# A change to a kernel

A Trainium2 kernel in raw Bass. Each change is traced through the code before it is run; then its result is given, and at the end why.

## The inputs

From the reference program:

~~~python
D_MODEL = 1024
BATCH = 1
SEQ = 512
DEPTH = 2
GRID_W = 64
CTX_LEN = 256
BRANCH = 256
MIX_WIDTH = 4 * BRANCH
CONV_K = 3
ATT_HEADS = 4
ATT_KV_HEADS = 2
HEAD_DIM = 64
ROPE_THETA = 10000.0
Q_BLOCK = 128
HG_HEADS = 4
HG_DK = BRANCH // HG_HEADS
HG_DV = BRANCH // HG_HEADS
HG_CHUNK = 64
FN_GROUPS = 4
FN_DIM = BRANCH // FN_GROUPS
EPS = 1e-6
IN_SPLITS = (256, 256, 256, 256,
             256, 128, 128, 256,
             256, 256, 256, 256, 256,
             256, 256)
IN_COLS = 3584
DEPTH_2 = 1
MEM_LEN = 256
ATTN_HEADS = 8
ATTN_KV_HEADS = 2
ATTN_HEAD_DIM = 64
ATTN_GROUP = ATTN_HEADS // ATTN_KV_HEADS
WINDOW = 128
ATTN_BLOCK = 128
DN_HEADS = 4
DN_HEAD_K = 128
DN_HEAD_V = 128
DN_CONV = 5
DN_CHUNK = 64
N_DIRS = 2
CROSS_HEADS = 4
CROSS_HEAD_DIM = D_MODEL // CROSS_HEADS
D_FF = -(-8 * D_MODEL // (3 * 256)) * 256
ATTN_WIDTH = ATTN_HEADS * ATTN_HEAD_DIM
DN_WIDTH = DN_HEADS * DN_HEAD_V
MIX_WIDTH_2 = ATTN_WIDTH + DN_WIDTH
_drawn_inputs = setup_inputs
def setup_inputs(seed=0):
    out = dict(first_inputs(seed))
    for name, value in second_inputs(seed + 1).items():
        if name != "x":
            out[name + "_2"] = value
    return out
def setup_inputs(seed=0):
    import zlib
    import numpy as np
    out = dict(_drawn_inputs(seed))
    spreads = {}
    factors = {'ctx': 6.41,
     'q_norm_g': 8.0,
     'k_norm_g': 8.0,
     'hgrn_lb': 4.22,
     'hgrn_norm_g': 2.711,
     'g_dn_out_2': 4.08,
     'attn_sink_2': 41.129,
     'g_mix_post_2': 3.407,
     'g_cross_pre_2': 4.478,
     'g_mem_2': 2.889,
     'g_cross_post_2': 12.92,
     'g_ffn_pre_2': 10.842,
     'g_ffn_post_2': 22.671}
    for name, (base, spread) in spreads.items():
        noise = np.random.default_rng([zlib.crc32(name.encode()), seed]).standard_normal(out[name].shape)
        drawn = base * np.exp(spread * noise) if base else spread * noise
        out[name] = __import__('jax').numpy.asarray(drawn.astype(out[name].dtype))
    for name, factor in factors.items():
        out[name] = (out[name] * factor).astype(out[name].dtype)
    return out
~~~

## The kernel

This version passes the check below. Parts that the changes do not touch are left out, as marked.

~~~python
from contextlib import ExitStack
import numpy as np
import concourse.bass as bass
from concourse import mybir
F32 = mybir.dt.float32
F32R = mybir.dt.float32r
I32 = mybir.dt.int32
ALU = mybir.AluOpType
ACT = mybir.ActivationFunctionType
AX = mybir.AxisListType
P = 128
D = 1024
# ... lines 13 to 15 left out
CH = 128
NCH, NLAT = TOK // CH, LAT // CH
EPS = 1e-6
DEPTH = 2
HD = 64
RING = 5
CHUNK = KT * P
HG_LEVELS = 6
# ... lines 24 to 31 left out
N_MOD = 3 * KT
MOD_FIRST = 2 * KT
N_GATE = N_MOD - MOD_FIRST
FOURIER_CHUNKS = {0: NLAT // 2 + 1, 1: NLAT // 2}
def chunk_plan():
    at, plan = 0, {}
# ... lines 38 to 63 left out
    at, out = 0, {}
# ... lines 65 to 68 left out
CONST_COLS, N_CONST = table([("ident", P), ("ones", P), ("pick", 2), ("pad", 62), ("ones_head", P), ("rot_pair", P), ("cos", LAT), ("sin", LAT),
# ... lines 70 to 80 left out
    at, plan = 0, {}
# ... lines 82 to 88 left out
def order(back, with_latent=True):
# ... lines 90 to 92 left out
def build(nc, tokens, mem, positions, weights, const_d, const2_d, par_d, out):
    with ExitStack() as ctx:
        def sb(name, shape, dt=F32):
            return ctx.enter_context(nc.sbuf_tensor(name, shape, dt))
        def sem(name):
            return ctx.enter_context(nc.semaphore(name))
# ... lines 99 to 118 left out
        wide_ps = ctx.enter_context(nc.psum_tensor("wide_ps", [P, 2, 1024], F32))
        pair_ps = ctx.enter_context(nc.psum_tensor("pair_ps", [P, 1024], F32))
        duo_ps = ctx.enter_context(nc.psum_tensor("duo_ps", [P, 1024], F32))
        xn_t = xn[:, :].rearrange("p (k t) -> p k t", k=KT)
        cst = {n: const[:, a:b] for n, (a, b) in CONST_COLS.items()}
# ... lines 124 to 127 left out
        row_max, neg_max, row_sum, row_inv = (small[:, 168 + 8 * n:176 + 8 * n] for n in range(4))
# ... lines 129 to 171 left out
        at_s, at_max, at_exp, at_p, at_pt_ps, at_pt, at_o_ps, at_out = (
            sem(n) for n in ("at_s", "at_max", "at_exp", "at_p", "at_pt_ps", "at_pt", "at_o_ps", "at_out"))
# ... lines 174 to 197 left out
        def keys_of(c):
            return (0, TOK) if c < NLAT else (LAT, TOK)
        ATT0 = {0: 0, 1: len(att_pairs(0))}
        ATT_TURNS = [3 if c < NLAT else 1 for ly in range(DEPTH) for _, c in att_pairs(ly)]
        TURN0 = [sum(ATT_TURNS[0:p]) for p in range(len(ATT_TURNS) + 1)]
        level_count = lambda ly, j, l, d: ((2 * ly + j) * HG_LEVELS + l) * 2 + d + 1
        qk_square, qk_root, qk_turned = root, qe_2[:, :], state_flat
        SILU_TILES = list(HQ) + [t + j for t in (HZ, AZ, FZ, CZ) for j in range(2)]
        def qk_tiles(ly):
            return [(AQ, width(ly, AQ)), (AQ + 1, width(ly, AQ)), (AK, TOK)]
        def hg_order(d):
# ... lines 209 to 214 stand in the diff
        ft_buf = xn[:, 2 * TOK:2 * TOK + 12 * 2 * P].rearrange("p (t f) -> p t f", f=2 * P)
        def ft_groups(ly):
            return [(s, j, 2 * g) for s in (0, 1)[:2 - ly] for j in range(2) for g in range((NLAT, 2)[s] // 2)]
        ft_units = lambda ly: [(s, j) for s in (0, 1)[:2 - ly] for j in range(2)]
        FT_GROUP0 = {0: 0, 1: len(ft_groups(0))}
        ft_group_count = lambda s, j: (2, 4, 5, 6)[2 * s + j]
        ft_bank = lambda s, j: (duo_ps, pair_ps)[s][:, 512 * j:512 * j + 512]
        ft_group_bank = lambda g: (pair_ps[:, :], wide_ps[:, 1, :])[g % 4 // 2][:, 512 * (g % 2):512 * (g % 2) + 512]
# ... lines 223 to 226 left out
        mod_ps = [duo_ps[:, 512 + 2 * N_MOD * ly:512 + 2 * N_MOD * (ly + 1)] for ly in range(DEPTH)]
        def mod_row_ps(ly, b):
            if ly == 0 and b < 4:
                return wide_ps[:, b % 2, 0:2 * P]
            if ly == 0 and b < KT:
                return pair_ps[:, 512 * (b % 2):512 * (b % 2) + 2 * P]
            return duo_ps[:, 768:1024]
        first_mod_ps = lambda b: duo_ps[:, 512 * (1 - b % 2):512 * (1 - b % 2) + 2 * MOD_FIRST]
# ... lines 235 to 262 left out
        tile_2 = place(22 * LAT).rearrange("p (n t) -> p n t", t=LAT)
# ... lines 264 to 310 left out
        row_max2, neg_max2, row_sum2, row_inv2, sink_e = (small[:, 212 + 4 * n:216 + 4 * n] for n in range(5))
# ... lines 312 to 359 left out
        WIN = [(i, c) for i in range(4) for c in range(NLAT)]
        win_bank = lambda n, r: wide_ps[:, n % 2, 512 * r:512 * r + 512]
        win_turned = pair_ps[:, :].rearrange("p (r t) -> p r t", r=2)
        win_stat = lambda v, n: v[:, 2 * (n % 2):2 * (n % 2) + 2]
        CROSS = [(hd, c) for hd in range(4) for c in range(NLAT)]
        def window_keys(c):
            a, b = max(c - 1, 0), min(c + 2, NLAT)
            return a * P, b * P, (a - c + 1) * P, (b - c + 1) * P
# ... lines 368 to 374 left out
        w_s, w_max, w_exp, w_p, w_pt_ps, w_pt, w_o_ps, w_out_s = (
            sem(n) for n in ("w_s", "w_max", "w_exp", "w_p", "w_pt_ps", "w_pt", "w_o_ps", "w_out"))
# ... lines 377 to 395 left out
        def _(sp):
# ... lines 397 to 412 left out
            with sp.Fori(0, turns) as turn:
                for s in range(RING):
                    sp.wait_ge(chunk_used, turn * RING + (lead - RING + s + 1))
                    sp.dma_start(ring[:, s, :], weights[turn * RING + (lead + s)]).then_inc(landed[s], 16)
# ... lines 417 to 425 left out
        def _(pool):
            def link(ins):
                pool_count[0] += 1
                ins.then_inc(pool_chain, 1)
                pool.wait_ge(pool_chain, pool_count[0])
# ... lines 431 to 449 left out
            def split_mix(ly):
# ... lines 451 to 456 left out
                pool.wait_ge(at_out, ATT0[ly] + len(att_pairs(ly)) // 2)
# ... lines 458 to 506 left out
            for n, c in enumerate(DN_CHUNKS):
                for d in range(2):
                    qk = dn_qk(dn_unit(d, chunk_at(d, c)))
                    pool.tensor_tensor(qk, qk, cst2[f"tri{d}"].unsqueeze(1).broadcast_to([P, 4, CH]), ALU.mult).then_inc(dn_qk_ready, 1)
# ... lines 511 to 520 left out
            pool.wait_ge(w_out_s, len(WIN))
# ... lines 522 to 535 left out
        def _(act):
            act_count = [0]
            def link(ins):
                act_count[0] += 1
                ins.then_inc(act_chain, 1)
                act.wait_ge(act_chain, act_count[0])
# ... lines 542 to 549 left out
            def inverse_root(dst, src, scale, done):
                logs_and_exps()
                link(act.activation(dst, src, ACT.Ln, bias=eps[:, 0:1], scale=scale))
                act.activation(dst, dst, ACT.Exp, scale=-0.5).then_inc(done, 1)
# ... lines 554 to 577 left out
            def evacuate(stage, tile, chunks, w, dst, func=ACT.Copy, rows=P, bank=None, at=0):
# ... lines 579 to 583 left out
                act.activation(dst, wide_ps[0:rows, g % 2 if bank is None else bank, at:at + w], func).then_inc(evacuated, 1)
# ... lines 585 to 606 left out
            def modulate(ly):
                for k in range(KT):
                    act.wait_ge(mod_ready, (2 * (k + 1), 2 * KT + 2)[ly])
                    act.wait_ge(scaled, 8 * ly + k + 1)
                    for s, (a, b) in enumerate(pieces(TOK)):
                        act.activation(xn_t[:, k, a:b], xn_t[:, k, a:b], ACT.Identity, bias=mod[:, ly, k, s:s + 1],
                                       scale=mod_scale[:, ly, k, s:s + 1]).then_inc(xn_ready, 1)
# ... lines 614 to 618 left out
            def lower_bounds():
                act.wait_ge(lb_ready, 1)
                act.activation(lb, lb_e, other(ACT.Sigmoid)).then_inc(lb_ready, 1)
                act.activation(lb_rest, lb_e, other(ACT.Sigmoid), scale=-1.0).then_inc(lb_ready, 1)
            def gates(ly, j, d):
                f, k, one = hg_f(d), hg_k(j, d), slice(2 * d + j, 2 * d + j + 1)
                ins = act.activation(f, k, other(ACT.Sigmoid))
                if ly == 0:
                    act.activation(k, k, ACT.Sigmoid, scale=-1.0).then_inc(hg_gate, 1)
# ... lines 628 to 631 left out
                act.activation(k, k, ACT.Copy, scale=lb_rest[:, one]).then_inc(hg_gate, 1)
# ... lines 633 to 660 left out
            def values_by_token(ly, j):
# ... lines 662 to 664 left out
                act.activation(hg_v, duo_ps[:, 0:TOK].rearrange("p (c f) -> p c f", c=NCH), ACT.Copy).then_inc(vt_ready, 1)
# ... lines 666 to 695 left out
            def attention_exps(ly, n):
                p, (a, b) = ATT0[ly] + n, keys_of(att_pairs(ly)[n][1])
                for r in range(2):
                    m = 2 * p + r
                    act.wait_ge(at_max, m + 1)
                    act.activation(pair_probs(p)[:, r * (b - a):(r + 1) * (b - a)], wide_ps[:, r, a:b], ACT.Exp,
                                   bias=neg_max[:, m % 4:m % 4 + 1], scale=HD ** -0.5,
                                   accum_out=row_sum[:, m % 4:m % 4 + 1]).then_inc(at_exp, 1)
            def attention(ly):
                act.wait_ge(vt_ps, 3 * ly + 3)
                act.activation(v_tok, pair_ps[:, 0:TOK].rearrange("p (c f) -> p c f", c=NCH), ACT.Copy).then_inc(vt_ready, 1)
# ... lines 707 to 723 stand in the diff
                if p >= 2:
                    act.wait_ge(at_o_ps, p - 1)
                act.activation(pair_probs_t(p)[:, 512 * q:512 * q + 512], turn_bank(g), ACT.Copy).then_inc(at_pt, 1)
            def fourier_copy(ly, g):
                act.wait_ge(ft_a_ps, FT_GROUP0[ly] + g + 1)
# ... lines 729 to 733 left out
            def output(ly):
                act.wait_ge(mod_ready, 2 * KT + 3)
                for n in range(KT):
# ... lines 737 to 753 left out
                    for s, (a, b) in enumerate(pieces(w)):
                        ins = act.activation(resid[:, n % 2, a:b], wide_ps[:, g % 2, a:b], ACT.Copy,
                                             scale=mod[:, ly, 2 * KT + n, s:s + 1])
# ... lines 757 to 860 left out
            def first_gate_steps():
                act.wait_ge(gate_step, G_SUM)
                logs_and_exps()
                act.activation(beta, ab[:, :, 8:16], ACT.Exp, scale=-1.0).then_inc(gate_step, 1)
                link(act.activation(g_soft, g_tok, ACT.Abs))
                link(act.activation(g_soft, g_soft, ACT.Exp, scale=-1.0))
                act.activation(g_soft, g_soft, ACT.Ln, bias=1.0).then_inc(gate_step, 1)
                act.activation(a_exp, prm["a_log"], ACT.Exp).then_inc(gate_step, 1)
            weight_leads("proj_2", 1)
            evacuate("ab_2", 0, PLAN["ab_2"] + 1, LAT, ab_rows, rows=32)
            for t in range(22):
# ... lines 872 to 875 left out
                if t == CUM_TILE + 1:
                    act.wait_ge(gate_step, G_CUM)
                    logs_and_exps()
                    act.activation(g_exp, g_neg, ACT.Exp, scale=-1.0).then_inc(gate_step, 1)
# ... lines 880 to 882 left out
                if 0 <= q < 12:
                    act.wait_ge(cv_sum, q + 1)
                    act.activation(tile_2[:, DQ2 + q, :], conv_y[q % 2], other(ACT.Silu)).then_inc(cv_ready, 1)
                n = t - DQ2 - 3
                if 0 <= n < 8:
# ... lines 888 to 890 left out
                    act.activation(l2_square[:, n % 2, :], tile_2[:, DQ2 + n, :], ACT.Square).then_inc(l2_sq, 1)
# ... lines 892 to 898 left out
            act.activation(v_tok[:, 0:NLAT, :], duo_ps[:, 0:LAT].rearrange("p (c f) -> p c f", c=NLAT), ACT.Copy).then_inc(v2_ready, 1)
            def window_transposed(n):
                a, b, _, _ = window_keys(WIN[n][1])
                act.wait_ge(w_pt_ps, n + 1)
                if n >= 2:
                    act.wait_ge(w_o_ps, n - 1)
                act.activation(probs_t(n)[:, 0:2 * (b - a)].rearrange("p (r t) -> p r t", r=2), win_turned[:, :, 0:b - a],
                               ACT.Copy).then_inc(w_pt, 1)
            for n in range(len(WIN) + 2):
# ... lines 908 to 911 left out
                a, b, _, _ = window_keys(WIN[n][1])
                act.wait_ge(w_max, n + 1)
                for r in range(2):
                    p = probs(n)[:, r * (b - a):(r + 1) * (b - a)]
                    one = slice(2 * (n % 2) + r, 2 * (n % 2) + r + 1)
                    act.activation(p, p, ACT.Exp, bias=neg_max2[:, one], accum_out=row_sum2[:, one]).then_inc(w_exp, 1)
                act.activation(win_stat(sink_e, n), win_stat(sink_e, n), ACT.Exp).then_inc(w_exp, 1)
# ... lines 919 to 924 left out
            for n, c in enumerate(DN_CHUNKS):
                for d in range(2):
# ... lines 927 to 936 left out
                    if c != chunk_at(d, 0):
                        if d and n >= 2:
                            act.wait_ge(dn_qg, DN_GROWN[n - 2])
                        act.activation(q_grow(0, c) if d == 0 else dn_grow(n), ps, ACT.Exp).then_inc(dn_grown, 1)
                    act.activation(s_decay[:, c, 4 * d:4 * d + 4], ps[:, :, last], ACT.Exp).then_inc(dn_g_used, 1)
                    act.wait_ge(act_chain, done)
                    act.activation(e, e, ACT.Exp, scale=-1.0).then_inc(dn_e_ready, 1)
# ... lines 944 to 951 left out
            for v in (tri_across, tri_straight):
                act.activation(v, zero[:, 0:1].broadcast_to([P, 2048]), ACT.Copy).then_inc(tri_placed, 1)
            for n in range(2):
                act.wait_ge(dn_p_ps, n + 1)
                act.activation(dn_corner(n), dn_bank(6 + n), ACT.Copy, scale=-1.0).then_inc(dn_p, 1)
# ... lines 957 to 985 left out
            def gained_leads(n, gain, before, stage):
                weight_leads(stage, 2)
                for k in range(KT):
                    act.wait_ge(x_ready, before + k + 1)
                    act.activation(as_r(lead_tile(k)[:, 0:LAT]), x_2[:, k, :], ACT.Copy, scale=prm[gain][:, k:k + 1]).then_inc(norm_lead, 1)
# ... lines 991 to 996 left out
            for m in range(len(CROSS) + 2):
# ... lines 998 to 1002 left out
                if m < len(CROSS):
                    one = slice(m % 4, m % 4 + 1)
# ... lines 1005 to 1007 left out
                    act.activation(probs(m)[:, 0:CTX], quad(m)[:, 0:CTX], ACT.Exp, bias=neg_max2[:, one],
                                   scale=256 ** -0.5, accum_out=row_sum2[:, one]).then_inc(c_exp, 1)
            closed("co", N_CROSS_POST, 1, "gu")
            gained_leads(N_FFN_PRE, "g_ffn_pre", KT, "gu")
            for t in range(44):
                if t:
                    leads_after("gu", t, "down")
                if t % 2 == 0:
                    act.wait_ge(evacuated, EVAC["gu"] + t + 1)
                    act.activation(tile_2[:, t // 2, :], tile_2[:, t // 2, :], other(ACT.Silu)).then_inc(ffn_gate, 1)
# ... lines 1018 to 1025 left out
            for i, (a, b) in enumerate(TOKEN_HALVES):
                act.wait_ge(last_half, i + 1)
                act.activation(y_2[:, KT - 1, a:b], wide_ps[:, g % 2, 512 * i:512 * i + b - a], ACT.Copy).then_inc(evacuated, 1)
# ... lines 1029 to 1035 left out
        def _(dve):
            dve_count = [0]
            def link(ins):
                dve_count[0] += 1
                ins.then_inc(dve_chain, 1)
                dve.wait_ge(dve_chain, dve_count[0])
            def modulation(ly):
                dve.wait_ge(mod_turned, len(MOD_BLOCKS))
                bias = prm["b_mod"][:, ly * N_MOD:(ly + 1) * N_MOD].unsqueeze(2).broadcast_to([P, N_MOD, 2])
                dve.tensor_tensor(mod[:, ly], mod_ps[ly].rearrange("p (n s) -> p n s", s=2), bias, ALU.add).then_inc(mod_ready, 1)
# ... lines 1046 to 1049 left out
            def first_modulation(b):
                dve.wait_ge(mod_turned, b + 1)
                bias = prm["b_mod"][:, b:b + KT + 1:KT].unsqueeze(2).broadcast_to([P, 2, 2])
                dve.tensor_tensor(mod[:, 0, b:b + KT + 1:KT], first_mod_ps(b).rearrange("p (n s) -> p n s", s=2)[:, b:b + KT + 1:KT], bias, ALU.add).then_inc(mod_ready, 1)
                dve.wait_ge(mod_ready, 2 * b + 1)
                dve.scalar_tensor_tensor(out=mod_scale[:, 0, b], in0=mod[:, 0, KT + b], scalar=1.0,
                                         in1=prm["norm_g"][:, b:b + 1].broadcast_to([P, 2]), op0=ALU.add, op1=ALU.mult).then_inc(mod_ready, 1)
            def first_gates():
                dve.wait_ge(mod_turned, len(MOD_BLOCKS))
                bias = prm["b_mod"][:, MOD_FIRST:N_MOD].unsqueeze(2).broadcast_to([P, N_GATE, 2])
# ... lines 1060 to 1081 left out
            def level(ly, j, l):
                w, b = width(ly, HQ[0]), 1 << l
                cols = 32 * len(chunk_list(ly))
                for d in range(2):
# ... lines 1086 to 1107 left out
                    dve.tensor_tensor(k, k, first(f, mine).broadcast_to([P, TOK // (2 * b), b]), ALU.mult).then_inc(lev_ready, 1)
# ... lines 1109 to 1125 left out
            def diagonal(ly, j):
# ... lines 1127 to 1129 left out
                dve.tensor_tensor(v, duo_ps[:, 0:w], v, ALU.mult).then_inc(hg_t, 1)
            def hgrn_out(ly, j):
# ... lines 1132 to 1135 left out
                o = proj[:, HI[j], 0:w].rearrange("p (c a t) -> p c a t", a=2, t=HD)
                ps = pair_ps[:, :].rearrange("p (a x) -> p a x", a=2)[:, :, 0:w // 2].rearrange("p a (c t) -> p c a t", t=HD)
# ... lines 1138 to 1147 left out
            def queries_keys(ly):
                for n, (t, w) in enumerate(qk_tiles(ly)):
# ... lines 1150 to 1155 left out
                    link(dve.tensor_tensor(qk_turned[:, 0:LAT], duo_ps[:, 0:LAT], cst["sin"], ALU.mult))
                    link(dve.tensor_tensor(x[:, 0:LAT], x[:, 0:LAT], cst["cos"], ALU.mult))
                    dve.tensor_tensor(x[:, 0:LAT], x[:, 0:LAT], qk_turned[:, 0:LAT], ALU.add).then_inc(qk_ready, 1)
            def attention_max(ly, n):
                p, (a, b) = ATT0[ly] + n, keys_of(att_pairs(ly)[n][1])
                for r in range(2):
                    m = 2 * p + r
                    one = slice(m % 4, m % 4 + 1)
                    dve.wait_ge(at_s, p + 1)
                    link(dve.tensor_reduce(row_max[:, one], wide_ps[:, r, a:b], AX.X, ALU.max))
                    dve.tensor_scalar(neg_max[:, one], row_max[:, one], -HD ** -0.5, None, ALU.mult).then_inc(at_max, 1)
            def attention(ly):
                pairs = att_pairs(ly)
# ... lines 1169 to 1182 stand in the diff
                        fourier_gate(ly, *ft_units(ly)[n - 1])
                    if n >= 3:
# ... lines 1185 to 1191 stand in the diff
                dve.wait_ge(ft_free, 4 * ly + 2 * s + j + 1)
                dve.tensor_tensor(fz, ft_sums(s, j), fz, ALU.mult).then_inc(ft_out, 1)
            def fourier(ly):
                for s, j in ft_units(ly):
                    h, y, t = ft_half(s), ft_bank(s, j), ft_sums(s, j)
                    back = bass.AP(tensor=t.tensor, offset=t.offset + 2 * h - 1, ap=[t.ap[0], [-1, h - 1]])
# ... lines 1198 to 1249 left out
            for ly in range(DEPTH):
# ... lines 1251 to 1289 left out
                dve.wait_ge(at_out, ATT0[ly] + len(att_pairs(ly)))
# ... lines 1291 to 1308 left out
            def half_turn():
# ... lines 1310 to 1312 left out
                turn = 2 * np.pi
# ... lines 1314 to 1358 left out
            dve.tensor_tensor(g_tok, ab[:, :, 0:8], prm["dt_bias"].unsqueeze(1).broadcast_to([P, NLAT, 8]), ALU.add).then_inc(gate_step, 1)
            dve.wait_ge(rope_table, 1)
            for n in range(5):
# ... lines 1362 to 1369 left out
                if n == 2:
                    dve.wait_ge(gate_step, G_CUM_PS)
                    for d in range(2):
                        dve.tensor_scalar(g_neg[:, :, 4 * d:4 * d + 4], duo_ps[:, 16 * d:16 * d + 16].rearrange("p (c n) -> p c n", c=NLAT),
# ... lines 1374 to 1377 left out
            for q in range(12):
                x, y = tile_2[:, DQ2 + q, :], conv_y[q % 2]
# ... lines 1380 to 1396 left out
            for n in range(len(WIN) + 4):
                if n < len(WIN):
                    i, c = WIN[n]
                    a, b, ma, mb = window_keys(c)
# ... lines 1401 to 1403 left out
                    for r in range(2):
                        one = slice(2 * (n % 2) + r, 2 * (n % 2) + r + 1)
                        link(dve.tensor_tensor_reduce(probs(n)[:, r * (b - a):(r + 1) * (b - a)], win_bank(n, r)[:, 0:b - a],
                                                      cst2["window"][:, ma:mb], HD ** -0.5, sinks[:, i, r:r + 1], ALU.add, ALU.max,
                                                      row_max2[:, one]))
                    link(dve.tensor_scalar(win_stat(neg_max2, n), win_stat(row_max2, n), -1.0, None, ALU.mult))
# ... lines 1410 to 1428 stand in the diff
                for d in range(2):
                    u = dn_unit(d, chunk_at(d, c))
                    last = CH - 1 if d == 0 else 0
                    kk, kq, e = by_head(dn_bank(2 + n % 2)), by_head(dn_bank(4 + n % 2)), dn_e(n, d)
                    dve.wait_ge(dn_kq_ps, n + 1)
                    dve.wait_ge(dn_e_ready, 2 * n + d + 1)
# ... lines 1435 to 1444 left out
            def squares_solved():
                dve.wait_ge(tri_placed, TRI_COPIED)
                dve.wait_ge(tri_turned, TRI_TURNED)
                link(dve.tensor_tensor(tri_pack, tri_pack, cst2["strict"].unsqueeze(1).broadcast_to([P, SQ, SQ]), ALU.mult))
                link(dve.transpose(tri_solve, tri_pack.rearrange("p m c -> p c m")))
                link(dve.memset(o_flat[:, 1024:2048:SQ + 1], 1.0))
                for j in range(1, SQ - 1):
# ... lines 1452 to 1454 left out
                    link(dve.tensor_tensor(tmp, tri_solve[:, j, j + 1:SQ].unsqueeze(1).broadcast_to([P, j, left]),
                                           tri_solve[:, 0:j, j:j + 1].broadcast_to([P, j, left]), ALU.mult))
                    link(dve.tensor_tensor(rows, rows, tmp, ALU.add))
                for n, (to, frm) in enumerate(((tri_across, tri_solve.rearrange("p c r -> p r c")), (tri_straight, tri_solve))):
                    dve.wait_ge(tri_placed, TRI_COPIED + n + 1)
                    for g, run in enumerate(SQUARE):
                        at = SQ * (g % 2)
                        dve.transpose(to[run].rearrange("p (m t) -> p t m", t=HD)[:, at:at + SQ, :], frm[run]).then_inc(tri_turned, 1)
            def half_masked(p):
                d = p % 2
                mask = cst2[f"inv{d}"].unsqueeze(1).broadcast_to([P, 8, HD])
# ... lines 1466 to 1587 left out
            for m in range(len(CROSS) + 4):
                if m < len(CROSS):
                    one = slice(m % 4, m % 4 + 1)
                    dve.wait_ge(c_s, m + 1)
                    link(dve.tensor_reduce(row_max2[:, one], quad(m)[:, 0:CTX], AX.X, ALU.max))
                    dve.tensor_scalar(neg_max2[:, one], row_max2[:, one], -256 ** -0.5, None, ALU.mult).then_inc(c_max, 1)
                if 1 <= m <= len(CROSS):
                    n = m - 1
                    one = slice(n % 4, n % 4 + 1)
                    dve.wait_ge(c_exp, n + 1)
                    link(dve.reciprocal(row_inv2[:, one], row_sum2[:, one]))
                    dve.tensor_scalar(probs(n)[:, 0:CTX], probs(n)[:, 0:CTX], row_inv2[:, one], None, ALU.mult).then_inc(c_p, 1)
                if m >= 4:
# ... lines 1601 to 1603 left out
                    dve.tensor_copy(o_c[:, 2 * hd:2 * hd + 2, c * CH:(c + 1) * CH],
                                    duo_ps[:, 512 * (n % 2):512 * (n % 2) + 256].rearrange("p (e t) -> p e t", e=2)).then_inc(c_out, 1)
# ... lines 1606 to 1608 left out
            for t in range(22):
# ... lines 1610 to 1615 left out
                dve.tensor_tensor(tile_2[:, t, :], tile_2[:, t, :], up_2[t % 2], ALU.mult).then_inc(ffn_ready, 1)
# ... lines 1617 to 1629 left out
        def _(pe):
# ... lines 1631 to 1699 left out
            def last_close(half):
# ... lines 1701 to 1705 left out
                pe.matmul(ps, cst["ones"], squares(N_FFN_POST)[:, 1, a:b], start=False, stop=True).then_inc(sq_used, 1)
# ... lines 1707 to 1810 left out
            def scores(ly, j, l, d):
# ... lines 1812 to 1821 left out
                for c in chunk_list(ly):
                    for a, tokens_half in enumerate(HALF):
                        for r, rows in enumerate(HALF):
                            last = pe.matmul(score_bank(d, r)[tokens_half, 32 * c:32 * c + 32], hg_k(j, d)[rows, chunk_cols(c, a)],
                                             halves(hg_q(d)[rows, chunk_cols(c, a)], 1 << l)[:, :, 1 - d, :], start=True, stop=True,
                                             skip_group_check=True)
# ... lines 1828 to 1837 left out
            def carried(ly, j):
# ... lines 1839 to 1847 left out
                for a in range(2):
                    last = pe.matmul(out_bank(a)[:, 0:64], zero[0:1, :], cst["cos"][0:1, 0:64], start=False, stop=True,
                                     skip_group_check=True)
# ... lines 1851 to 1903 left out
            def query_key_sums(ly, tile):
# ... lines 1905 to 1907 left out
                if 1 <= n <= 3:
# ... lines 1909 to 1911 left out
                        pe.wait_ge(qk_ready, m)
                    pe.matmul(duo_ps[:, 0:LAT], cst["rot_pair"], proj[:, qk_tiles(ly)[n - 1][0], 0:LAT], start=True, stop=True).then_inc(qk_rot, 1)
                if n <= 2:
                    t, w = qk_tiles(ly)[n]
                    m = 3 * ly + n
                    pe.wait_ge(qk_sq, m + 1)
                    for a, b in pieces(w):
                        last = pe.matmul(pair_ps[:, a:b], cst["ones_head"], qk_square[:, a:b], start=True, stop=True)
                    last.then_inc(qk_ms, 1)
            def attention_scores(ly, n):
                i, c = att_pairs(ly)[n]
                for a, b in ([(0, LAT)] if c < NLAT else []) + [(LAT, TOK)]:
                    for r in range(2):
                        rows = slice(64 * r, 64 * r + 64)
                        last = pe.matmul(wide_ps[:, r, a:b], proj[rows, AQ + i, c * CH:(c + 1) * CH],
                                         proj[rows, AK, a:b], start=True, stop=True)
# ... lines 1928 to 1935 stand in the diff
                    if n == 1:
                        pe.wait_ge(ft_free, (4, 6)[ly])
# ... lines 1938 to 1952 stand in the diff
                        if n >= 4:
                            pe.wait_ge(at_out, p - 3)
                        for t in range((b - a) // P):
                            for r in range(2):
                                at = r * (b - a) + t * P
                                last = pe.matmul(duo_ps[64 * r:64 * r + 64, 512 * (p % 2):512 * (p % 2) + CH],
                                                 v_tok[:, a // P + t, 64 * r:64 * r + 64], pair_probs_t(p - 2)[:, at:at + P],
                                                 start=t == 0, stop=t == (b - a) // P - 1, skip_group_check=True)
                        last.then_inc(at_o_ps, 1)
            def fourier(ly):
                chunk = PLAN[f"dft{ly}"]
                first = FT_GROUP0[ly]
                for g, (s, j, t0) in enumerate(ft_groups(ly)):
# ... lines 1966 to 1968 left out
                    for e in range(2):
                        last = pe.matmul(ft_group_bank(g)[:, 2 * P * e:2 * P * e + 2 * P],
                                         proj[:, FU + j, lo + (t0 + e) * P:lo + (t0 + e + 1) * P], cst["dft_ch"], start=True, stop=True)
# ... lines 1972 to 1974 left out
                for s in (0, 1)[:2 - ly]:
                    n_t, h = (NLAT, 2)[s], ft_half(s)
                    for j in range(2):
                        pe.wait_ge(ft_a, first + ft_group_count(s, j))
                        for tt in range(n_t):
# ... lines 1980 to 1982 left out
                            pe.matmul(ft_bank(s, j)[:, 0:h + 1], a[:, 0:P], wt[:, base:base + h + 1], start=tt == 0, stop=False,
                                      skip_group_check=True)
                            last = pe.matmul(ft_bank(s, j)[:, h + 1:2 * h], a[:, P:2 * P], wt[:, base + h + 1:base + 2 * h], start=False,
                                             stop=tt == n_t - 1, skip_group_check=True)
# ... lines 1987 to 1994 left out
                        else:
                            pe.matmul(ft_bank(s, j)[:, 0:64], zero[0:1, :], cst["cos"][0:1, 0:64], start=False, stop=True,
                                      skip_group_check=True).then_inc(ft_y_ps, 1)
# ... lines 1998 to 2111 left out
            for t in range(22):
# ... lines 2113 to 2124 left out
                if 0 <= n < 5:
# ... lines 2126 to 2130 left out
                    pe.matmul(pair_ps[:, 512 * (n % 2):512 * (n % 2) + LAT], cst2["rot_half"], tile_2[:, n, :], start=True,
                              stop=True).then_inc(rp_rot, 1)
                n = t - 11
                if 0 <= n < 8:
# ... lines 2135 to 2139 left out
                    pe.matmul(pair_ps[:, 512 * (n % 2):512 * (n % 2) + LAT], cst["ones"], l2_square[:, n % 2, :], start=True,
# ... lines 2141 to 2146 left out
            for c in range(NLAT):
                last = pe.transpose(duo_ps[:, c * CH:(c + 1) * CH], tile_2[:, AV2, c * CH:(c + 1) * CH], cst["ident"])
# ... lines 2149 to 2151 left out
            for n in range(len(WIN) + 3):
                if n < len(WIN):
                    i, c = WIN[n]
                    a, b, _, _ = window_keys(c)
                    if n >= 2:
                        pe.wait_ge(w_max, n - 1)
                    for r in range(2):
                        rows = slice(64 * r, 64 * r + 64)
                        last = pe.matmul(win_bank(n, r)[:, 0:b - a], tile_2[rows, i, c * CH:(c + 1) * CH], tile_2[rows, AK2, a:b],
                                         start=True, stop=True)
                    last.then_inc(w_s, 1)
# ... lines 2163 to 2169 stand in the diff
                        for t in range((b - a) // P):
# ... lines 2171 to 2176 stand in the diff
                    a, b, _, _ = window_keys(c)
                    pe.wait_ge(w_pt, m + 1)
                    if m >= 2:
                        pe.wait_ge(w_out_s, m - 1)
                    for t in range((b - a) // P):
                        for r in range(2):
                            at = r * (b - a) + t * P
                            last = pe.matmul(duo_ps[64 * r:64 * r + 64, 512 * (m % 2):512 * (m % 2) + CH],
                                             v_tok[:, a // P + t, 64 * r:64 * r + 64], probs_t(m)[:, at:at + P],
                                             start=t == 0, stop=t == (b - a) // P - 1, skip_group_check=True)
                    last.then_inc(w_o_ps, 1)
            def four(out_ap, lhs, rhs, **flags):
# ... lines 2189 to 2191 left out
            pe.wait_ge(w_out_s, len(WIN))
            pe.wait_ge(l2_ready, 8)
            pe.wait_ge(gate_step, G_DONE)
            for n, c in enumerate(DN_CHUNKS):
                run = slice(c * CH, (c + 1) * CH)
                wide = lambda v: v.broadcast_to([P, P])
# ... lines 2198 to 2203 left out
                four(by_head(dn_bank(2 + n % 2)), lambda hd: tile_2[:, DK2 + hd, run], lambda hd: tile_2[:, DK2 + hd, run])
                four(by_head(dn_bank(4 + n % 2)), lambda hd: tile_2[:, DK2 + hd, run], lambda hd: tile_2[:, DQ2 + hd, run]).then_inc(dn_kq_ps, 1)
                if n:
                    pe.wait_ge(dn_tok, n)
                for hd in range(4):
                    pe.transpose(by_head(dn_bank(6))[:, hd, :], tile_2[:, DK2 + hd, run], cst["ident"])
                for hd in range(4):
                    last = pe.transpose(by_head(dn_bank(7))[:, hd, :], tile_2[:, DV2 + hd, run], cst["ident"])
# ... lines 2212 to 2223 left out
            def inverse_products(p):
# ... lines 2225 to 2231 left out
                for m in range(8):
# ... lines 2233 to 2236 left out
                    for rows in HALF:
                        last = pe.matmul(halves(dn_bank(4 + p % 2)[rows, at], SQ)[:, :, 1 - side, :], dn_half(p)[rows, at],
                                         halves(dn_inv(p)[rows, at], SQ)[:, :, 1 - side, :], start=True, stop=True,
                                         skip_group_check=True)
# ... lines 2241 to 2262 left out
            for s in range(NLAT):
                at = [chunk_at(d, s) for d in range(2)]
                run = [slice(c * CH, (c + 1) * CH) for c in at]
                if s:
                    for d in range(2):
                        pe.wait_ge(dn_s, 2 * s + d - 1)
                        four(by_head(dn_bank(d)), lambda hd: tile_2[:, DK2 + hd, run[d]], lambda hd: s_dn[:, d, hd, :]).then_inc(dn_ks_ps, 1)
                    pe.wait_ge(dn_qg, DN_GROWN[NLAT - 1])
                    for d in range(2):
                        pe.wait_ge(dn_o, 2 * s + d - 1)
                        for hd in range(4):
                            pe.matmul(by_head(dn_bank(6 + d))[:, hd, :], s_dn[:, d, hd, :], q_grow(d, at[d])[:, hd, :], start=hd == 0, stop=False,
                                      skip_group_check=True)
# ... lines 2276 to 2289 left out
                for d in range(2):
                    u = dn_unit(d, s)
                    pe.wait_ge(dn_v, 2 * s + d + 1)
                    for hd in range(4):
                        last = pe.matmul(by_head(dn_bank(6 + d))[:, hd, :], dn_vn(d)[:, hd, :], dn_qk(u)[:, hd, :], start=s == 0, stop=True,
                                         skip_group_check=True)
# ... lines 2296 to 2413 left out
def level_masks(back):
    t = np.arange(HD)
    one = np.concatenate([half_mask(1 << l, back)[0:HD, 0:HD][:, ((t >> l) & 1) == (0 if back else 1)] for l in range(HG_LEVELS)], 1)
# ... lines 2417 to 2423 left out
def constants():
# ... lines 2425 to 2432 left out
    pairs = [(64 * h + 2 * i, 64 * h + 2 * i + 1) for h in range(2) for i in range(32)]
# ... lines 2434 to 2456 left out
    for ly in range(DEPTH):
# ... lines 2458 to 2508 left out
    got = run_bass_kernel_spmd(nc, [arrays], core_ids=[0]).results[0]["out"]
    return np.ascontiguousarray(got.transpose(2, 1, 0).reshape(1, LAT, D))
~~~

## The check

Each version is built for the chip and then run in the instruction-level simulator with its race detector on. The run must end, and the outputs must be finite and agree with the reference within bounds. A version can fail by a data race, a semaphore race, a deadlock, NaN or inf, wrong values, a read of memory that it has not written, or a refusal by the build. The simulator fills memory that was never written with NaN and refuses most reads of bytes that still belong to an earlier tile.

## Change 1, to the kernel above

~~~diff
--- before.py
+++ after.py
@@ -209,6 +209,7 @@
             return list(range(2 * NCH))[::-1] if d else [8, 9, 10, 11, 0, 1, 2, 3, 4, 5, 6, 7]
         pair_probs = lambda p: xn[:, 2 * TOK * (p % 2):2 * TOK * (p % 2) + 2 * TOK]
         pair_probs_t = lambda p: work[:, 2 * (p % 2):2 * (p % 2) + 2].rearrange("p n t -> p (n t)")
+        inverse_rows = lambda p: duo_ps[:, 512 * (p % 2) + CH * (1 + p // 2 % 2):512 * (p % 2) + CH * (2 + p // 2 % 2)]
         turn_bank = lambda g: pair_ps[:, 512 * (g % 2):512 * (g % 2) + 512]
         probs = lambda m: xn[:, TOK * (m % 3):TOK * (m % 3) + TOK]
         probs_t = lambda m: xn[:, TOK * (3 + m % 2):TOK * (4 + m % 2)]
@@ -707,17 +708,12 @@
                 pairs = att_pairs(ly)
                 for n in range(1, len(pairs) + 1):
                     p = ATT0[ly] + n
-                    turned_copy(p - 1, 0)
-                    for r in range(2):
-                        if n < len(pairs):
-                            a, b = keys_of(pairs[n][1])
-                            m = 2 * p + r
-                            act.wait_ge(at_max, m + 1)
-                            act.activation(pair_probs(p)[:, r * (b - a):(r + 1) * (b - a)], wide_ps[:, r, a:b], ACT.Exp,
-                                           bias=neg_max[:, m % 4:m % 4 + 1], scale=HD ** -0.5,
-                                           accum_out=row_sum[:, m % 4:m % 4 + 1]).then_inc(at_exp, 1)
-                        if r + 1 < ATT_TURNS[p - 1]:
-                            turned_copy(p - 1, r + 1)
+                    for q in range(min(2, ATT_TURNS[p - 1])):
+                        turned_copy(p - 1, q)
+                    if n < len(pairs):
+                        attention_exps(ly, n)
+                    if ATT_TURNS[p - 1] == 3:
+                        turned_copy(p - 1, 2)
             def turned_copy(p, q):
                 g = TURN0[p] + q
                 act.wait_ge(at_pt_ps, g + 1)
@@ -1169,14 +1165,9 @@
                 for n in range(1, len(pairs) + 3):
                     p = ATT0[ly] + n
                     if n <= len(pairs):
-                        a, b = keys_of(pairs[n - 1][1])
-                        for r in range(2):
-                            m = 2 * p - 2 + r
-                            one = slice(m % 4, m % 4 + 1)
-                            prob = pair_probs(p - 1)[:, r * (b - a):(r + 1) * (b - a)]
-                            dve.wait_ge(at_exp, m + 1)
-                            link(dve.reciprocal(row_inv[:, one], row_sum[:, one]))
-                            dve.tensor_scalar(prob, prob, row_inv[:, one], None, ALU.mult).then_inc(at_p, 1)
+                        both = slice(2 * ((p - 1) % 2), 2 * ((p - 1) % 2) + 2)
+                        dve.wait_ge(at_exp, 2 * p)
+                        dve.reciprocal(row_inv[:, both], row_sum[:, both]).then_inc(at_p, 1)
                     if n < len(pairs):
                         attention_max(ly, n)
                     if n <= len(ft_units(ly)):
@@ -1185,7 +1176,8 @@
                         i, c = pairs[n - 3]
                         az = proj[:, AZ + i, c * CH:(c + 1) * CH]
                         dve.wait_ge(at_o_ps, p - 2)
-                        dve.tensor_tensor(az, duo_ps[:, 512 * ((p - 3) % 2):512 * ((p - 3) % 2) + CH], az, ALU.mult).then_inc(at_out, 1)
+                        link(dve.tensor_tensor(az, duo_ps[:, 512 * ((p - 3) % 2):512 * ((p - 3) % 2) + CH], az, ALU.mult))
+                        dve.tensor_tensor(az, inverse_rows(p - 3), az, ALU.mult).then_inc(at_out, 1)
             def fourier_gate(ly, s, j):
                 a, b = ((0, LAT), (LAT, TOK))[s]
                 fz = proj[:, FZ + j, a:b]
@@ -1410,19 +1402,18 @@
                     dve.tensor_tensor(win_stat(sink_e, n), win_stat(neg_max2, n), sinks[:, i, :], ALU.add).then_inc(w_max, 1)
                 if 1 <= n <= len(WIN):
                     m = n - 1
-                    a, b, _, _ = window_keys(WIN[m][1])
                     dve.wait_ge(w_exp, 3 * m + 3)
                     link(dve.tensor_tensor(win_stat(row_sum2, m), win_stat(row_sum2, m), win_stat(sink_e, m), ALU.add))
-                    link(dve.reciprocal(win_stat(row_inv2, m), win_stat(row_sum2, m)))
-                    for r in range(2):
-                        one = slice(2 * (m % 2) + r, 2 * (m % 2) + r + 1)
-                        p = probs(m)[:, r * (b - a):(r + 1) * (b - a)]
-                        dve.tensor_scalar(p, p, row_inv2[:, one], None, ALU.mult).then_inc(w_p, 1)
+                    if m >= 3:
+                        dve.wait_ge(w_o_ps, m - 2)
+                    dve.reciprocal(win_stat(row_inv2, m), win_stat(row_sum2, m)).then_inc(w_p, 1)
                 if n >= 4:
                     m = n - 4
                     i, c = WIN[m]
                     dve.wait_ge(w_o_ps, m + 1)
-                    dve.tensor_copy(tile_2[:, i, c * CH:(c + 1) * CH], duo_ps[:, 512 * (m % 2):512 * (m % 2) + CH]).then_inc(w_out_s, 1)
+                    o = tile_2[:, i, c * CH:(c + 1) * CH]
+                    link(dve.tensor_copy(o, duo_ps[:, 512 * (m % 2):512 * (m % 2) + CH]))
+                    dve.tensor_tensor(o, inverse_rows(m), o, ALU.mult).then_inc(w_out_s, 1)
             def heads(v):
                 return v.unsqueeze(2).broadcast_to([P, 4, CH])
             def lower_and_products(n, c):
@@ -1928,8 +1919,20 @@
                 last.then_inc(at_s, 1)
             def attention(ly):
                 pairs = att_pairs(ly)
+                def turn(p, q):
+                    g = TURN0[p] + q
+                    pe.wait_ge(at_exp, 2 * p + 1 if q == 0 and ATT_TURNS[p] == 3 else 2 * p + 2)
+                    if g >= 2:
+                        pe.wait_ge(at_pt, g - 1)
+                    for t in range(4):
+                        last = pe.transpose(turn_bank(g)[:, t * P:(t + 1) * P],
+                                            pair_probs(p)[:, 512 * q + t * P:512 * q + (t + 1) * P], cst["ident"])
+                    last.then_inc(at_pt_ps, 1)
                 for n in range(1, len(pairs) + 2):
                     p = ATT0[ly] + n
+                    ahead = 1 < n <= len(pairs) and ATT_TURNS[p - 1] == 3
+                    if ahead:
+                        turn(p - 1, 0)
                     if n < len(pairs):
                         pe.wait_ge(at_exp, 2 * p)
                         attention_scores(ly, n)
@@ -1938,15 +1941,13 @@
                         by_token(proj[:, AV, :], pair_ps, vt_ps)
                         pe.wait_ge(vt_ready, 3 * ly + 3)
                     if n <= len(pairs):
-                        for q in range(ATT_TURNS[p - 1]):
-                            g = TURN0[p - 1] + q
-                            pe.wait_ge(at_p, 2 * p - 1 if q == 0 and ATT_TURNS[p - 1] == 3 else 2 * p)
-                            if g >= 2:
-                                pe.wait_ge(at_pt, g - 1)
-                            for t in range(4):
-                                last = pe.transpose(turn_bank(g)[:, t * P:(t + 1) * P],
-                                                    pair_probs(p - 1)[:, 512 * q + t * P:512 * q + (t + 1) * P], cst["ident"])
-                            last.then_inc(at_pt_ps, 1)
+                        for q in range(ahead, ATT_TURNS[p - 1]):
+                            turn(p - 1, q)
+                        pe.wait_ge(at_p, p)
+                        if n >= 5:
+                            pe.wait_ge(at_out, p - 4)
+                        pe.matmul(inverse_rows(p - 1), row_inv[:, 2 * ((p - 1) % 2):2 * ((p - 1) % 2) + 2].unsqueeze(2).broadcast_to([P, 2, HD]),
+                                  cst["ident"], start=True, stop=True, skip_group_check=True)
                     if n >= 2:
                         a, b = keys_of(pairs[n - 2][1])
                         pe.wait_ge(at_pt, TURN0[p - 1])
@@ -2163,7 +2164,7 @@
                 if 2 <= n <= len(WIN) + 1:
                     m = n - 2
                     a, b, _, _ = window_keys(WIN[m][1])
-                    pe.wait_ge(w_p, 2 * m + 2)
+                    pe.wait_ge(w_exp, 3 * m + 2)
                     if m:
                         pe.wait_ge(w_pt, m)
                     for r in range(2):
@@ -2171,6 +2172,11 @@
                             at = r * (b - a) + t * P
                             last = pe.transpose(win_turned[:, r, t * P:(t + 1) * P], probs(m)[:, at:at + P], cst["ident"])
                     last.then_inc(w_pt_ps, 1)
+                    pe.wait_ge(w_p, m + 1)
+                    if m >= 4:
+                        pe.wait_ge(w_out_s, m - 3)
+                    pe.matmul(inverse_rows(m), win_stat(row_inv2, m).unsqueeze(2).broadcast_to([P, 2, HD]), cst["ident"], start=True,
+                              stop=True, skip_group_check=True)
                 if n >= 3:
                     m = n - 3
                     i, c = WIN[m]
~~~

### Trace

1. Hunks in order.
 - `inverse_rows(p)` names a 128-column strip of `duo_ps`: bank half `p % 2`, start column 128 or 256 by `p // 2 % 2`.
 - ACT `attention`: order of `turned_copy` and the exps (`pair_probs`, `at_exp`, `at_pt`).
 - DVE `attention`: one reciprocal per pair into two `row_inv` columns, with `at_p` now +1 per pair. The output takes a second multiply, by `inverse_rows(p - 3)`.
 - DVE window: no multiply of `probs`, `w_p` +1 per item, a new wait on `w_o_ps`, and a multiply at the output.
 - PE attention: `turn`, transposes gated by `at_exp`, first turn moved ahead of the scores, new matmul into `inverse_rows(p - 1)`.
 - PE window: wait changed to `w_exp, 3 * m + 2`, new matmul into `inverse_rows(m)`.

2. Is the algebra right? The matmul computes `lhsT.T @ ident`. With `lhsT[k, 64r+j] = row_inv[k, r]`, the result at `[64r+j, t]` is `row_inv[t, r]`. The output matmul places head r on partitions 64r to 64r+63 with tokens along the columns, so the factors line up. For m = 2p + r, `m % 4` is `2 * (p % 2) + r`, which matches `both`. Normalising after the value product is equivalent. The window's sum still includes the sink before its reciprocal. Values are sound.

3. Are the operands legal? Stationary `[P, 2, 64]` is 128 columns with a step of 0 in the last dim, and partitions come from dim 0. Output is 128 fp32 inside one 2 KiB bank (columns 128 to 384 of 512). Each DVE multiply has one PSUM input and one SBUF input. `range(ahead, ...)` with a Python bool gives 1 or 0. No line here invites a refusal.

4. Do the `start=True` flags damage an open sum? Attention trip n writes `inverse_rows(p - 1)` in bank `(p-1) % 2`, then runs the whole output group of pair p-2 in bank `p % 2`. Each output group closes within its trip, and clearing bits leaves data alone. The strip of pair p-2, lying in the output's bank, keeps its bytes. The window is the same with m and m-1. No accumulation is lost.

5. PE turns by hand, ly 0. n=1: `ahead` is False, scores(1) wait `at_exp >= 2`, then turns g=0,1,2, where g=2 waits `at_pt >= 1`. n=2: turn(1,0) has g=3, waits `at_exp >= 3` and `at_pt >= 2`. ACT trip 1 copies 0 and 1 before exps(1), and exps(1) need scores(1), already issued. Then scores(2) wait `at_exp >= 4`. Turn g=4 waits `at_pt >= 3`, which ACT gives after exps(1). No cycle. A one-turn pair waits `2 * p + 2`, both heads, and a three-turn pair's first 512 columns belong to head 0, of 768. On the last pair no scores follow, and the same gates suffice.

6. Can the reciprocal overwrite `row_inv` before PE reads it? DVE trip n writes the slot last read by inverse(p-3), on PE trip n-2. Its wait `at_exp >= 2p` needs exps of pair p-1, hence `at_max`, hence `at_s >= p`, from scores on PE trip n-1. TensorE matmuls complete in program order, so the read is over. Reads of `pair_probs(p-2)` are likewise finished before scores(n), which exps(n) depend on.

7. The window counterpart: reciprocal(m) reuses the slot of inverse(m-2), on PE trip m. For m >= 3 the wait `w_o_ps >= m - 2` covers output m-3, issued after that inverse. For m=2 there is no such wait. The protection would be the DVE wait on scores of item 3, among lines 1401 to 1403 left out; reading `win_bank(3, r)` at all requires those scores, issued after inverse(0). At m=15 the explicit wait asks 13: output 12 on PE trip 15, after inverse(13). Covered.

8. Window progress: PE trip m+2 waits `w_p >= m + 1`, given on DVE trip m+1 after `w_exp >= 3m+3`. DVE trip n's output waits `w_o_ps >= n - 3`, from PE trip n-1, which needs no DVE trip later than n-2. For m=4 `w_out_s >= 1` is given on DVE trip 4, before PE trip 6 needs it. The loop progresses.

9. First use of `duo_ps` in the window: inverse(0) writes bank 0 columns 128 to 255, where V transposes stood. It follows `w_p >= 1`, hence `w_exp >= 3`, hence ACT work placed after the `v_tok` copy on a FIFO engine. In attention the n=1 wait on `ft_free` precedes inverse(0). Both first writes are protected.

10. Same bytes, later: inverse(P) reuses the strip of P-4 and waits `at_out, p - 4` = P-3, so pairs through P-4 are complete. For the window `m - 3` does likewise. By bytes there is no overlap.

11. By bank, though? Take attention ly 0, n=3, p=3. PE writes `inverse_rows(2)`: bank half 0, columns 256 to 383, all four quadrants. Its gates are `at_p >= 3` and the turn waits; `n >= 5` is false. DVE trip 3 issues the reciprocal giving `at_p` = 3, then `attention_max`, then after `at_o_ps >= 1` reads `duo_ps[:, 0:128]` and `inverse_rows(0)`, columns 128 to 255 of the same bank. Output 0 was issued on PE trip 2. So that read comes after the increment PE waits for, and nothing makes PE wait for it to end.

12. Does another chain close that? The `at_out >= p - 3` wait comes after the inverse matmul. The `at_pt` copies wait only for `at_o_ps`. `at_exp` depends on `at_max`, issued before the DVE output multiply. On n=5, `at_out >= 1` covers pair 0, while DVE may be reading pair 2, in inverse(4)'s bank 0. The old code wrote this bank only in the output group, after the previous user of the bank was finished.

13. The window repeats it: inverse(2), PE trip 4, bank half 0, waits `w_p >= 3` from DVE trip 3. DVE trip 4 then reads item 0 from bank half 0 after `w_o_ps >= 1`, set on PE trip 3. No `w_out_s` wait applies at m=2. The Trainium skill's PSUM page says a TensorE write and a VectorE read in one bank and quadrant collide even at disjoint columns, and asks for guards by bank. The kernel's own `first_mod_ps` alternates banks for disjoint columns, consistent with that discipline.

14. Weighing: values, deadlock, memory initialisation and byte-level reuse hold up. The remaining fault is the unordered TensorE write against the VectorE read of one `duo_ps` bank, met first around the third attention pair of layer 0 and again in the window loop. It rests on the check treating a bank as the unit, as the PSUM rule does; a detector that compares only bytes would let it through. The forecast is a PSUM bank conflict.

Verdict before the run: it fails with a data race (chance of passing: 33 in 100).

### Result

The version was refused by the build.

~~~text
AssertionError: matmul: the stationary operand (lhsT) lowers to [[520, 128], [1, 2], [0, 64]], which must be a [K, M] pattern with exactly one free dimension (got 3 dims including the partition dim); slice or rearrange lhsT so its free dims merge (the compiler back end: "RHS AP can only have one free dimension")
  line 2514, in kernel: build(nc, *args, out)
  line 1620, in build: @block.tensor
  line 2054, in _: attention(ly)
  line 1949, in attention: pe.matmul(inverse_rows(p - 1), row_inv[:, 2 * ((p - 1) % 2):2 * ((p - 1) % 2) + 2].unsqueeze(2).broadcast_to([P, 2, HD]),
~~~

## Trying a fix

The message refuses the stationary operand [[520, 128], [1, 2], [0, 64]]: 128 partitions, two reciprocal columns at step 1, 64 repeats at step 0. Steps 1 and 0 cannot merge, so two free dimensions remain where one is allowed. The change's `unsqueeze(2).broadcast_to([P, 2, HD])` in attention, line 1949, set it off; step 3 accepted this shape. The window's `win_stat(row_inv2, m)` operand has the same slip. A repair must give each matmul one free dimension: one matmul per head, with a `[P, 1]` column broadcast to `[P, HD]`, writing partitions 64r to 64r+63, keeps the algebra and needs no new buffer. Those lines also need the bank guard missing in steps 11 to 13: `at_out >= p - 2` and `w_out_s >= m - 1` wait for the bank's previous output reads.

~~~diff
--- before.py
+++ after.py
@@ -1945,8 +1945,10 @@
                             turn(p - 1, q)
                         pe.wait_ge(at_p, p)
-                        if n >= 5:
-                            pe.wait_ge(at_out, p - 4)
-                        pe.matmul(inverse_rows(p - 1), row_inv[:, 2 * ((p - 1) % 2):2 * ((p - 1) % 2) + 2].unsqueeze(2).broadcast_to([P, 2, HD]),
-                                  cst["ident"], start=True, stop=True, skip_group_check=True)
+                        if n >= 3:
+                            pe.wait_ge(at_out, p - 2)
+                        for r in range(2):
+                            at = 2 * ((p - 1) % 2) + r
+                            pe.matmul(inverse_rows(p - 1)[64 * r:64 * r + 64, :], row_inv[:, at:at + 1].broadcast_to([P, HD]),
+                                      cst["ident"], start=True, stop=True, skip_group_check=True)
                     if n >= 2:
                         a, b = keys_of(pairs[n - 2][1])
@@ -2174,8 +2176,9 @@
                     last.then_inc(w_pt_ps, 1)
                     pe.wait_ge(w_p, m + 1)
-                    if m >= 4:
-                        pe.wait_ge(w_out_s, m - 3)
-                    pe.matmul(inverse_rows(m), win_stat(row_inv2, m).unsqueeze(2).broadcast_to([P, 2, HD]), cst["ident"], start=True,
-                              stop=True, skip_group_check=True)
+                    if m >= 2:
+                        pe.wait_ge(w_out_s, m - 1)
+                    for r in range(2):
+                        pe.matmul(inverse_rows(m)[64 * r:64 * r + 64, :], win_stat(row_inv2, m)[:, r:r + 1].broadcast_to([P, HD]),
+                                  cst["ident"], start=True, stop=True, skip_group_check=True)
                 if n >= 3:
                     m = n - 3
~~~

Each stationary pattern becomes 128 partitions with a single 64-wide, step-0 dimension, and the two halves fill the same 128 rows as before. The stricter waits could close a cycle, but the awaited outputs need only `at_o_ps` or `w_o_ps` from the previous PE trip and scores already issued in the current one. The remaining risk lies in left-out waits and in a fault that the refusal hid; a pass is more likely than not. Chance of passing: 80 in 100.

The patched version passed the check.

The build now accepts both per-head operands, and the simulator's run passed; it was not run on a chip. The patch cures the refusal. The bank waits were never tested alone, so their need is unproven by a run; they give up the overlap that the second strip allowed. The words "need only" in the section on the fix are false: DVE also waits at `at_exp, 2 * p`, `w_exp, 3 * m + 3` and, through `fourier_gate`, `ft_free`.

## Why change 1 failed

These two free dims, of 2 and 64 elements, do not merge into one: the outer step is 1, not the inner step times the inner count, here 0 × 64 = 0. That weights take one free dim comes from the compiler back end, as the build quotes it. Before the change no matmul read the reciprocals: DVE applied `row_inv[:, one]` and `row_inv2[:, one]` as per-partition scalars.

The trace in hindsight. Step 3 went wrong. It read "Stationary `[P, 2, 64]` is 128 columns with a step of 0 in the last dim" and closed with "No line here invites a refusal". It checked the column count and the partitions, and did not ask whether the free dims merge.

Step 12 is loose: `turned_copy` waits for `at_pt_ps` first and for `at_o_ps` when `p >= 2`, so "only" is false, though neither wait orders the DVE read.

Step 14 calls the bank conflict "the remaining fault" and forecasts it; that is wrong as a forecast, because the build refused the operand first. The conflict of steps 11 to 13 follows from the printed waits, but no run showed it. The patched version does not have it: before the matmuls into `inverse_rows(p - 1)`, `pe.wait_ge(at_out, p - 2)` covers pair p-3, the bank's last user. In the window `pe.wait_ge(w_out_s, m - 1)` covers item m-2.

To carry over. When a change gives a matmul a new broadcast or strided stationary operand, write out its [step, count] pairs and check that the free dims merge into one, since counting its columns does not show this.
